# A change to a kernel

A Trainium2 kernel in raw Bass. Each change is traced through the code before it is run; then its result is given, and at the end why.

## The inputs

From the reference program:

~~~python
D_MODEL = 1024
BATCH = 1
SEQ = 512
DEPTH = 1
EPS = 1e-6
D_MIX = D_MODEL
GLA_HEADS = 4
GLA_DK = 64
GLA_DV = 128
GLA_WIDTH = GLA_HEADS * GLA_DV
GLA_QK_WIDTH = GLA_HEADS * GLA_DK
GLA_GATE_RANK = 16
GLA_GATE_NORMALIZER = 16.0
GLA_CHUNK = 64
SSD_HEADS = 8
SSD_HEAD_DIM = 64
SSD_WIDTH = SSD_HEADS * SSD_HEAD_DIM
SSD_GROUPS = 2
SSD_STATE = 64
SSD_CONV = 4
SSD_CHUNK = 128
SSD_BC_WIDTH = SSD_GROUPS * SSD_STATE
SSD_CONV_DIM = SSD_WIDTH + 2 * SSD_BC_WIDTH
IN_SIZES = (GLA_QK_WIDTH, GLA_QK_WIDTH, GLA_WIDTH, GLA_GATE_RANK, GLA_WIDTH,
            SSD_WIDTH, SSD_CONV_DIM, SSD_HEADS)
IN_TOTAL = (2 * GLA_QK_WIDTH + 2 * GLA_WIDTH + GLA_GATE_RANK
            + SSD_WIDTH + SSD_CONV_DIM + SSD_HEADS)
PEER_HEADS = 8
PEER_KEYS = 128
PEER_EXPERTS = PEER_KEYS * PEER_KEYS
PEER_TOPK = 16
PEER_DQ = 256
PEER_HALF = PEER_DQ // 2
PEER_BLOCK = 128
CHUNK = 64
D_CONV = 1024
CONV_WIDTH = 3
HEAD_DIM = 64
N_HEADS = 16
D_ATT = N_HEADS * HEAD_DIM
Q_BLOCK = 128
def setup_inputs(seed=0):
    out = dict(first_inputs(seed))
    for name, value in second_inputs(seed + 1).items():
        if name != "x":
            out[name + "_2"] = value
    return out
def setup_inputs(seed=0):
    import zlib
    import numpy as np
    out = dict(_drawn_inputs(seed))
    spreads = {}
    factors = {'conv_b_2': 4.179, 'norm_final_g_2': 2.887}
    for name, (base, spread) in spreads.items():
        noise = np.random.default_rng([zlib.crc32(name.encode()), seed]).standard_normal(out[name].shape)
        drawn = base * np.exp(spread * noise) if base else spread * noise
        out[name] = jnp.asarray(drawn.astype(out[name].dtype))
    for name, factor in factors.items():
        out[name] = (out[name] * factor).astype(out[name].dtype)
    return out
~~~

## The kernel

This version passes the check below. Parts that the changes do not touch are left out, as marked.

~~~python
from contextlib import ExitStack
import numpy as np
import concourse.bass as bass
from concourse import mybir
F32 = mybir.dt.float32
BF16 = mybir.dt.bfloat16
I32 = mybir.dt.int32
U32 = mybir.dt.uint32
ALU = mybir.AluOpType
ACT = mybir.ActivationFunctionType
AX_X = mybir.AxisListType.X
P = 128
T = 512
TB = T // P
D = 1024
KT = D // P
# ... lines 17 to 19 left out
GH, GDK, GDV, GC = 4, 64, 128, 64
# ... lines 21 to 31 left out
AH, ADH = 16, 64
EG, EPG, DE = 4, 8, 512
NE = EG * EPG
CAP = 64
PASSES = T // CAP
CW = 2048
RING = 4
# ... lines 39 to 51 left out
N_MOE = NE * 6
MOE_RING = 12
# ... lines 54 to 65 left out
C_MOE = C_WO2 + N_WO2
# ... lines 67 to 75 left out
SM_IN, SM_F, SM_R = 40, 16, EG + NE
O_IN, O_F, O_R = 0, KT * SM_IN, KT * (SM_IN + SM_F)
# ... lines 78 to 84 left out
GATE_ROW = TD
GATES = PK // 2 * P * 2 * GATE_ROW
ZERO_PARTS = 16
# ... lines 88 to 118 left out
def build_program(nc, w_all, x_in, cols_in, small_in, rows_in, out):
    ctx = ExitStack()
    with ctx:
        def sb(name, shape, dt=F32):
            return ctx.enter_context(nc.sbuf_tensor(name, shape, dt))
        def sem(name):
            return ctx.enter_context(nc.semaphore(name))
        w_st = sb("w_st", [P, RING, CW])
        w_hi = sb("w_hi", [P, RING, CW], BF16)
        w_lo = sb("w_lo", [P, RING, CW], BF16)
        res = sb("res", [P, TB, D])
# ... lines 130 to 135 left out
        ident = sb("ident", [P, P])
# ... lines 137 to 151 left out
        ps = ctx.enter_context(nc.psum_tensor("ps", [P, 8, 512], F32))
        def col(name, i=0, n=1):
            return cols[:, _cols[name] + i:_cols[name] + i + n]
        def view(at, *shape, dt=F32):
            n = int(np.prod(shape)) * (2 if dt == BF16 else 4) // 4
            assert at + n <= ARENA, (at, n)
            v = arena[:, at:at + n]
            if dt != F32:
                v = v.bitcast(dt)
            names = "abcd"[:len(shape)]
            return v.rearrange(f"p ({' '.join(names)}) -> p {' '.join(names)}",
                               **{c: s for c, s in zip(names, shape)}) if len(shape) > 1 else v
# ... lines 164 to 214 left out
        zeros = xn_flat[:, 3584:3584 + GATE_ROW]
# ... lines 216 to 272 left out
        xeT = view(6144, 2, 2, KT, CAP, dt=BF16)
# ... lines 274 to 276 left out
        hidT = view(o, DE // P, 2, CAP, dt=BF16); o += DE // P * CAP
        y_st = view(o, 2, D); o += 2 * D
        assert o <= TB * D
        y_g = view(0, TB, 2, D)
        o = TB * 2 * D
# ... lines 282 to 292 left out
        e_of = view(o, 2, TB); o += 2 * TB
        r_exp = view(o, TB, EG + 1); o += TB * (EG + 1)
        g_sum = view(o, TB); o += TB
        w_den = view(o, TB); o += TB
# ... lines 297 to 309 stand in the diff
        tok_e = view(o, 2, TB, NE); o += 2 * TB * NE
        n_rows = view(o, 1); o += 1
        n_rows_i = view(o, 1, dt=I32); o += 1
        row_i = view(o, NE + 1, dt=I32); o += NE + 1
        row_n = view(o, NE); o += NE
        tok_1 = view(o, TB); o += TB
        idx = view(o, 2, dt=I32); o += 2
        ARENA_SLOTS = 4
        after = o + ARENA_SLOTS * CW
        s_0 = view(after, TB, CAP, dt=BF16); after += TB * CAP // 2
        r_0 = view(after, TB); after += TB
# ... lines 321 to 332 stand in the diff
        r_inv = sb("r_inv", [P, 2])
        w_ld = [sem(f"w_ld{s}") for s in range(RING)]
        w_hi_done = sem("w_hi_done")
        w_lo_done = sem("w_lo_done")
# ... lines 337 to 342 left out
        res_done, ffn_ld = sem("res_done"), sem("ffn_ld")
# ... lines 344 to 372 left out
        g_zero, place_done = sem("g_zero"), sem("place_done")
# ... lines 374 to 381 left out
        rt_mm, rt_x, rt_e, rt_pick, rt_rank, rt_dest = (sem(n) for n in ("rt_mm", "rt_x", "rt_e", "rt_pick", "rt_rank", "rt_dest"))
# ... lines 383 to 386 left out
        moe_ld = w_ld + [sem(f"moe_ld{s}") for s in range(RING, MOE_RING // 2)]
        moe_mm = sem("moe_mm")
        sil_done, hid_mul, hid_hi, hid_lo, hid_tp = (sem(n) for n in ("sil_done", "hid_mul", "hid_hi", "hid_lo", "hid_tp"))
        y_low, y_out = sem("y_low"), sem("y_out")
# ... lines 391 to 396 stand in the diff
        F_QC = F_CONV + 2 * N_CONV
        F_AO = F_QC + 2 * N_QC
        f_of = lambda n: F_QC + 2 * (n - C_QC)
        G_P1, G_WOUT, G_V2, G_WO2 = 0, 3, 5, 7
# ... lines 401 to 419 left out
        PASS = N_MOE
        moe = lambda r, i, c: r * NE + 2 * i + c
        pairs_of = lambda r, i, c: r * (NE // 2) + i + c // 2
        def moe_loads(r, i, pair):
            before = C_MOE // RING if pair < RING else 0
            return 16 * (2 * (r * (PASS // MOE_RING) + i) + (before + 2))
        def wait(eng, semaphore, count):
            if not isinstance(count, int) or count > 0:
                eng.wait_ge(semaphore, count)
        def every_expert(first, step, last, looped=NE - 2):
            def one_pass(eng, r):
                first(r)
                with eng.Fori(0, looped // 2) as i:
                    for c in (1, 2):
                        step(r, i, c)
                last(r)
            return one_pass
        def more_passes(eng, one_pass, gather=None):
            eng.wait_ge(rt_dest, 1)
            with eng.If(eng.value_load(n_rows_i[0:1, 0:1], min_val=0, max_val=T) > CAP):
# ... lines 440 to 449 stand in the diff
            eng.dma_start(g_in[:, c % 2, :, :].rearrange("p j t -> p (j t)"), gate_rows[n]).then_inc(h_ld[c % 2], 16)
        NORMS = [(2, 0), (2, 1), (3, 0), (3, 1), (2, 2), (3, 2), (2, 3), (3, 3)]
        TURNED_AFTER = {(3, 1): 0, (2, 2): 1, (2, 3): 2, (3, 3): 3}
        norm_at = {n: 2 * TB + k + 1 for k, n in enumerate(NORMS)}
# ... lines 454 to 461 left out
        def _(sp):
            for tb in range(TB):
                sp.dma_start(res[:, tb, :], x_in[tb * P:(tb + 1) * P, :]).then_inc(x_ld[tb], 16)
            sp.dma_start(cols[:, :], cols_in).then_inc(cols_ld, 16)
            for n in range(RING):
                sp.dma_start(w_st[:, n, :], w_all[n]).then_inc(w_ld[n], 16)
                if n == 0:
                    sp.dma_start(small, small_in).then_inc(small_ld, 16)
            sp.dma_start(ffn_row[:, :], rows_in[4].rearrange("o (k p) -> p (o k)", p=P), allow_slow_non_contiguous=True).then_inc(ffn_ld, 16)
            with sp.Fori(1, C_MOE // RING) as i:
                for s in range(RING):
                    sp.wait_ge(w_lo_done, i * RING + (s + 1 - RING))
                    sp.dma_start(w_st[:, s, :], w_all[i * RING + s]).then_inc(w_ld[s], 16)
            def one_pass(eng, r):
                for s in range(MOE_RING):
                    if s < RING:
                        sp.wait_ge(w_lo_done, C_MOE + r * PASS + (s + 1 - RING))
                    elif not isinstance(r, int):
                        sp.wait_ge(w_lo_done, C_MOE + r * PASS + (s + 1 - MOE_RING))
                    elif s < RING + ARENA_SLOTS:
                        sp.wait_ge(mix_lo, KT)
                    elif s < MOE_RING - 2:
                        sp.wait_ge(rt_mm, 1)
                    else:
                        sp.wait_ge(pk_lo, TB)
                    sp.dma_start(moe_st[s], w_all[C_MOE + s]).then_inc(moe_ld[s // 2], 16)
                with sp.Fori(1, PASS // MOE_RING) as i:
                    for s in range(MOE_RING):
                        sp.wait_ge(w_lo_done, C_MOE + r * PASS + i * MOE_RING + (s + 1 - MOE_RING))
                        if s % 2 == 0:
# ... lines 492 to 499 stand in the diff
            sp.wait_ge(cols_ld, 16 * (1 + TB))
        @block.gpsimd
        def _(pool):
            def load_row(n):
                if n >= 2:
                    pool.wait_ge(row_used, n - 1)
                pool.dma_start(row[:, n % 2, :], rows_in[n].to_broadcast([P, D])).then_inc(row_ld[n % 2], 16)
            load_row(0)
            pool.memset(ident[:, :], 0.0)
# ... lines 509 to 513 left out
            pool.affine_select(out=ident[:, :], in_=ident[:, :], compare_op=ALU.not_equal, fill=1.0, base=0,
                               pattern=[[-1, P]], channel_multiplier=1)
            pool.affine_select(out=tri_le[:, :], in_=ones[:, :], compare_op=ALU.is_ge, fill=0.0, base=0,
# ... lines 517 to 519 left out
            pool.affine_select(out=neg_gt[:, :], in_=neg_gt[:, :], compare_op=ALU.is_ge, fill=NEG, base=0,
# ... lines 521 to 529 left out
            pool.tensor_copy(ident_b[:, :], ident[:, :]).then_inc(const_step, 1)
# ... lines 531 to 535 left out
                load_row(n)
            pool.wait_ge(tp_done, KT)
            pool.memset(zeros, 0.0).then_inc(const_step, 1)
            pool.wait_ge(const_step, 4)
            cells = gate_dram[0:GATES].rearrange("(p a x) -> p a x", p=P, x=GATE_ROW)
# ... lines 541 to 546 stand in the diff
            gate_cells = gate_dram.rearrange("(r o) -> r o", o=1)
# ... lines 548 to 554 stand in the diff
                    pool.wait_ge(u_out, 2 * n + 2 + (k % SPREAD_PER_CHUNK > 0))
                if k % (SLOTS // PARTS) == 0:
                    pool.wait_ge(place_done, k * PARTS // SLOTS + 1)
                spread(k // SLOTS + 1, k % SLOTS)
            acts = act_dram.rearrange("n p (t o) -> (n p t) o", o=1)
            values_in = w_all.rearrange("n p (j d) -> (n p j) d", j=2)
            def load_act(k):
                pool.indirect_dma_start(act_0[:, k:k + 1], None, acts,
                                        bass.IndirectOffsetOnAxis(ap=h_idx[:, k:k + 1], axis=0)).then_inc(act_ld[k // ROWS % 2], 16)
            def load_value(k):
                pool.indirect_dma_start(v_rows[k % ROWS], None, values_in,
                                        bass.IndirectOffsetOnAxis(ap=v_idx[:, k:k + 1], axis=0)).then_inc(row_in[k % ROWS], 16)
# ... lines 567 to 594 left out
            def gather(p, rows=idx):
                pool.indirect_dma_start(x_g[0:CAP, p, :, :].rearrange("p a d -> p (a d)"), None, x_dram,
                                        bass.IndirectOffsetOnAxis(ap=rows[0:CAP, p:p + 1], axis=0),
                                        bounds_check=T - 1, oob_is_err=False).then_inc(xe_ld[p], 16)
            def next_rows(i, c):
                pool.tensor_tensor(idx[0:CAP, c % 2:c % 2 + 1], row_i[0:CAP, bass.ds(2 * i + c, 1)], zero_i[0:CAP, 0:1], ALU.add)
            def gather_next(r, i, c):
                pool.wait_ge(xe_tp, 2 * moe(r, i, c) + 2)
# ... lines 603 to 605 left out
            def store(r, i, c):
                pool.wait_ge(y_out, moe(r, i, c) + 2)
                pool.dma_start(y_dram[moe(r, i, c)], y_st[0:CAP, c % 2, :]).then_inc(y_stored[c % 2], 16)
            pool.memset(row_i[:, NE:NE + 1], 0)
            def first(r):
                pool.wait_ge(rt_row, r + 1)
                if isinstance(r, int):
                    gather(1, row_i)
                else:
                    pool.tensor_tensor(idx[0:CAP, 0:2], row_i[0:CAP, 0:2], zero_i[0:CAP, :], ALU.add)
                    pool.drain()
                    gather(0)
                    gather(1)
# ... lines 619 to 621 left out
                if isinstance(r, int):
                    next_rows(0, 3)
                    gather(0)
                    pool.drain()
                else:
                    gather_next(r, 0, 2)
            def step(r, i, c):
                gather_next(r, i, c + 2)
# ... lines 630 to 646 stand in the diff
            def chunk(n):
                pe.wait_ge(w_lo_done, n + 1)
            def mm3(dst, l_hi, l_lo, r_hi, r_lo, start, stop):
                pe.matmul(dst, l_hi, r_hi, start=start, stop=False)
                pe.matmul(dst, l_hi, r_lo, start=False, stop=False)
                return pe.matmul(dst, l_lo, r_hi, start=False, stop=stop)
            def feature_tile(f, n, half, r_hi, r_lo, bank=None, cols=slice(0, T), done=True):
# ... lines 654 to 657 left out
                for kt in range(KT):
                    w = slice(half * D + kt * P, half * D + (kt + 1) * P)
                    last = mm3(dst, w_hi[:, n % RING, w], w_lo[:, n % RING, w], r_hi[:, kt, cols], r_lo[:, kt, cols],
                               kt == 0, kt == KT - 1)
                if done:
                    last.then_inc(ft_done, 1)
            def block_tiles(n, banks, l_hi, l_lo, tb, between=None):
                rows = slice(tb * P, (tb + 1) * P)
# ... lines 666 to 682 left out
            def token_tiles(n, bank, l_hi, l_lo, split=None, before=0, behind=None):
                for part in range(2):
# ... lines 685 to 687 left out
                    for tb in range(TB):
                        rows = slice(tb * P, (tb + 1) * P)
# ... lines 690 to 715 left out
            for m in range(2 * N_P1F):
                if m == 0:
                    for half in range(2):
                        pe.wait_ge(tp_lo, 4 * half + 4)
# ... lines 720 to 753 left out
            for hh in range(2):
                for c in range(NGC):
                    for j in range(2):
                        rows, t0 = slice(hh * GDK, (hh + 1) * GDK), c * GC
# ... lines 758 to 776 left out
            for j in range(2):
                for c in range(NGC):
                    rows = slice((c % 2) * GC, (c % 2 + 1) * GC)
# ... lines 780 to 786 left out
            def linear_outputs(tb):
# ... lines 788 to 790 left out
                for par in range(2):
                    rows, c = slice(par * GC, (par + 1) * GC), 2 * tb + par
# ... lines 793 to 800 left out
            def gate_rows_of(part, tb):
                rows = slice(tb * P, (tb + 1) * P)
# ... lines 803 to 866 left out
            def token_part(n, part):
                chunk(n + part)
                for tb in range(TB):
                    rows = slice(tb * P, (tb + 1) * P)
# ... lines 871 to 944 left out
            def values_of(c, tb, done=None):
                rows = slice((tb - 1) * P, tb * P)
# ... lines 947 to 979 left out
            turned = lambda blocks: pe.wait_ge(tp_lo, 3 * KT + 2 * blocks)
# ... lines 981 to 1010 left out
            def tile_between(j, step):
                tile, kt = (step // KT if j + 1 < AH // 2 else 2 + step // KT), step % KT
                n, half = (CHUNK_QK(j + 1) if tile < 2 else CHUNK_CO(j)), tile % 2
# ... lines 1014 to 1082 left out
            def turn_res(n):
                tb, half = n // 2, n % 2
                pe.wait_ge(tp_lo, 5 * KT + n - 1)
                pe.wait_ge(res_done, 2 * TB + tb + 1 if half else 2 * TB)
# ... lines 1087 to 1090 left out
            def router(tb):
                pe.wait_ge(small_done, 3)
                pe.wait_ge(tp_lo, 5 * KT + 2 * tb + 2)
                for kt in range(KT):
                    rows, w = slice(tb * P, (tb + 1) * P), slice(O_R + kt * SM_R, O_R + (kt + 1) * SM_R)
# ... lines 1096 to 1114 left out
            pe.drain().then_inc(moe_mm, RING)
# ... lines 1116 to 1140 left out
            def expert_rows(r, i, c):
                pe.wait_ge(xe_ld[c % 2], 16 * (pairs_of(r, i, c) + c % 2))
                wait(pe, xe_done, moe(r, i, c))
# ... lines 1144 to 1148 left out
            def expert_in(r, i, c, k, bank, within=None, behind=None):
                for part in range(2):
                    chunk(C_MOE + r * PASS + 12 * i + (k + part))
                    for j in range(4):
                        kt, w = part * 4 + j, slice(j * DE, (j + 1) * DE)
                        if within and kt == KT // 2:
                            pe.wait_ge(hid_mul, moe(r, i, c))
# ... lines 1156 to 1161 left out
                    last.then_inc(moe_mm, 1)
            def expert_gate(r, i, c, within=None):
                wait(pe, sil_done, moe(r, i, c))
                pe.wait_ge(xe_done, moe(r, i, c) + 1)
                expert_in(r, i, c, 6 * c - 2 if c else 0, 0, within)
            def expert_up(r, i, c, behind=None):
                wait(pe, hid_mul, moe(r, i, c))
# ... lines 1169 to 1180 left out
            def expert_down(r, i, c, k):
                pe.wait_ge(hid_lo, moe(r, i, c) + 1)
                pe.wait_ge(y_out, moe(r, i, c) + 1)
                for part in range(2):
                    chunk(C_MOE + r * PASS + 12 * i + (k + part))
                    for product in (down_both, down_rest) if part == 0 else (down_rest, down_both):
                        for j in range(2):
                            for half in range(2):
                                last = product(k, part, j, half)
                    last.then_inc(moe_mm, 1)
            def first(r):
                if isinstance(r, int):
                    expert_0_rows()
                pe.wait_ge(rt_tok, r + 1)
                for n in range(2 * TB):
                    last = pe.matmul(ps[0:CAP, 5, 0:NE], row_one[:, n // TB, n % TB, :], tok_e[:, n // TB, n % TB, :], start=n == 0, stop=n == 2 * TB - 1)
                last.then_inc(rt_sum, 1)
                if not isinstance(r, int):
# ... lines 1199 to 1201 left out
            def step(r, i, c, more=True):
                expert_gate(r, i, c, lambda: expert_hidden(r, i, c - 1))
                if more:
                    expert_rows(r, i, c + 1)
# ... lines 1206 to 1216 stand in the diff
        @block.scalar
        def _(act):
            split = [0]
            def hi(n, dst=None):
# ... lines 1221 to 1224 left out
                act.activation(dst, w_st[:, n % RING, :], ACT.Copy).then_inc(w_hi_done, 1)
            def ahead(n):
                while split[0] <= min(n + AHEAD, C_MOE - 1):
                    hi(split[0])
                    split[0] += 1
            def norm(use, tb, ready, count, src=None):
                act.wait_ge(ready, count)
                act.activation(xn[:, tb, :], res[:, tb, :] if src is None else src, ACT.Square, accum_out=ss[:, tb:tb + 1])
                act.drain()
                act.activation(sd[:, tb:tb + 1], ss[:, tb:tb + 1], ACT.Sqrt, scale=1.0 / D, bias=eps[:, :]).then_inc(sd_done, 1)
            def transposed(use, weight=None, dst=a_hi, blocks=range(TB), bank=0, banks=2):
                for n in range(2 * blocks[0], 2 * blocks[-1] + 2):
                    act.wait_ge(tp_done, KT * use + n + 1)
                    if weight is None:
                        act.activation(dst[:, (n % 2) * 4:(n % 2) * 4 + 4, (n // 2) * P:(n // 2 + 1) * P],
                                       ps[:, bank + n % banks, :].rearrange("p (k t) -> p k t", k=4), ACT.Copy).then_inc(tp_hi, 1)
                    else:
                        act.activation(dst[:, n, :], ps[:, bank + n % 2, :], ACT.Copy, scale=weight(n)).then_inc(tp_hi, 1)
# ... lines 1243 to 1252 left out
            act.activation(small_hi[:, 0:O_R], small[:, 0:O_R], ACT.Copy).then_inc(small_hi_done, 1)
# ... lines 1254 to 1256 left out
            for m in range(2 * N_P1F):
# ... lines 1258 to 1260 left out
                if m < 4:
                    act.activation(qk[:, m, :], bank, ACT.Copy, scale=GDK ** -0.5 if m < 2 else 1.0).then_inc(ft_out, 1)
                else:
                    act.activation(xbc[:, m - 4, 4:], bank, ACT.Copy).then_inc(ft_out, 1)
                if m == 2:
                    act.wait_ge(small_done, 2)
                    act.activation(small_hi[:, O_R:N_SPLIT], small[:, O_R:N_SPLIT], ACT.Copy).then_inc(small_hi_done, 1)
                if m == 0:
                    act.wait_ge(sm_done, SM_IN_AT)
                    act.activation(sm[0:SM_IN, :], ps[0:SM_IN, 2, :], ACT.Copy).then_inc(sm_out, 1)
# ... lines 1271 to 1285 left out
                if m == 5:
                    act.wait_ge(sm_done, SM_DTA)
                    act.activation(dta.rearrange("p t s h -> p (t s h)"), ps[:, 3, 0:TB * 2 * SH], ACT.Copy).then_inc(sm_out, 1)
# ... lines 1289 to 1297 left out
            def inner_rows(n):
                act.wait_ge(xt_tp, n + 1)
                dst = xt[:, n, :] if n < TB else bt.rearrange("p t n -> p (t n)")
                act.activation(dst, ps[:, 6 + n % 2, :], ACT.Copy).then_inc(xt_c, 1)
            def linear_norm(tb):
# ... lines 1303 to 1305 left out
                act.activation(o_s[:, tb % 2, :], ps[:, 4 + tb % 2, :], ACT.Copy).then_inc(gla_oc, 1)
# ... lines 1307 to 1311 left out
            for g in range(3):
                ahead(C_P1T + 2 * g)
                if g == 1:
                    for j in range(2):
                        act.wait_ge(gla_kt, j + 1)
                        act.activation(k_endT[:, j, :, :].rearrange("p t d -> p (t d)"), ps[:, 6 + j, :], ACT.Copy).then_inc(gla_ktc, 1)
# ... lines 1318 to 1323 left out
                    inner_rows(0)
                if g == 2:
                    for tb in range(TB):
                        linear_norm(tb)
# ... lines 1328 to 1334 stand in the diff
                        act.activation(xn[:, tb, (g - 1) * 512:g * 512], ps[:, tb, :], ACT.Silu).then_inc(tok_out, 1)
                    if g == 1:
                        for n in INNER_BEHIND.get((1, tb), ()):
                            inner_rows(n)
            def first_half_out(n):
                act.wait_ge(tp_done, KT + n + 1)
                act.activation(a_hi[:, n, :], ps[:, SIDE[n % 2], :], ACT.Copy, scale=col("gla_norm")).then_inc(tp_hi, 1)
# ... lines 1342 to 1351 left out
            for g in range(SG):
                last = act.activation(sc_s[:, :, g, :], ps[:, SCORE[g], :].rearrange("p (t l) -> p t l", t=TB), ACT.Copy)
# ... lines 1354 to 1374 left out
            for m in range(2 * N_QUERY):
                ahead(C_QUERY + m // 2)
                act.wait_ge(ft_done, F_QUERY + m + 1)
                act.activation(q_hi[:, m, :], ps[:, 4 + m % 4, :], ACT.Copy).then_inc(q_hi_done, 1)
            ahead(C_U - 1)
            act.drain().then_inc(u_out, 2)
            def hi_in_loop(c, arrived, done, count):
                s = (c + AHEAD) % RING
                act.wait_ge(w_ld[s], arrived)
                act.wait_ge(done, count)
                act.activation(w_hi[:, s, :], w_st[:, s, :], ACT.Copy).then_inc(w_hi_done, 1)
# ... lines 1386 to 1393 left out
            def products_hi(c):
                act.activation(h_hi[:, c % 2, :, :], h_f[:, c % 2, :, :], ACT.Copy).then_inc(h_hi_done, 1)
# ... lines 1396 to 1456 left out
            def conv_hi(j):
                act.wait_ge(cv_mul, j + 1)
                act.activation(c_hi[:, j, :], cv_s[:, j % 2, :], ACT.Copy).then_inc(cv_hi, 1)
            for j in range(KT):
                for a, dst in enumerate((cu_s, cc_s, cb_s)):
# ... lines 1462 to 1466 left out
                    act.activation(dst[:, j % 2, :], ps[:, 4 + m % 4, :], ACT.Copy).then_inc(ft_out, 1)
# ... lines 1468 to 1472 left out
            def copy_queries(j):
# ... lines 1474 to 1476 left out
                for hh in range(2):
                    rows = slice(hh * ADH, (hh + 1) * ADH)
# ... lines 1479 to 1491 left out
            def values_out(g):
                for tb in range(TB):
                    act.wait_ge(tok_done, TB * (G_V2 + g) + tb + 1)
                    act.activation(v_s[:, tb, g * 512:(g + 1) * 512], ps[:, 2 * g + tb, :], ACT.Copy).then_inc(tok_out, 1)
# ... lines 1496 to 1533 left out
            def mix_high(j):
                act.wait_ge(mix_done, j + 1)
                act.activation(m_split[:, j, 0, :], mix_s[:, j % 2, :], ACT.Copy).then_inc(mix_hi, 1)
# ... lines 1537 to 1548 left out
            def turned(n):
                act.wait_ge(tp_done, 5 * KT + n + 1)
                act.activation(a_hi[:, (n % 2) * 4:(n % 2) * 4 + 4, (n // 2) * P:(n // 2 + 1) * P],
                               ps[:, n % 2, :].rearrange("p (k t) -> p k t", k=4), ACT.Copy).then_inc(tp_hi, 1)
# ... lines 1553 to 1559 left out
            act.activation(xn[:, TB - 1, :], res[:, TB - 1, :], ACT.Copy, scale=rstd[:, TB - 1:TB]).then_inc(xn_done, 1)
            def hi_of(r, i, k):
                s = k % RING
                pair = k % MOE_RING // 2
                act.wait_ge(moe_ld[pair], moe_loads(r, i + k // MOE_RING, pair))
                act.wait_ge(moe_mm, r * PASS + 12 * i + (k + 1))
                act.activation(w_hi[:, s, :], moe_st[k % MOE_RING], ACT.Copy).then_inc(w_hi_done, 1)
            def rows_0_out():
                for half in range(2):
                    act.wait_ge(xe_tp, 4 + half + 1)
# ... lines 1570 to 1572 left out
            def rows_out(r, i, c):
                act.wait_ge(xe_tp, 2 * moe(r, i, c) + 6)
                act.activation(xeT[:, c % 2, :, :, :].rearrange("p a k t -> p a (k t)"), ps[:, 6:8, 0:KT * CAP], ACT.Copy).then_inc(xe_done, 1)
            def silu(r, i, c, k):
                wait(act, hid_mul, moe(r, i, c))
                act.wait_ge(moe_mm, r * PASS + 12 * i + (k + 2 + RING))
                act.activation(sil[0:CAP, :], ps[0:CAP, 0, :], ACT.Silu).then_inc(sil_done, 1)
            def hidden_hi(r, i, c):
                act.wait_ge(hid_tp, moe(r, i, c) + 1)
                act.activation(hidT[:, :, 0, :], ps[:, 4, 0:DE // P * CAP].rearrange("p (f t) -> p f t", t=CAP), ACT.Copy).then_inc(hid_hi, 1)
            def outputs(r, i, c, k):
                act.wait_ge(moe_mm, r * PASS + 12 * i + (k + 2 + RING))
                act.wait_ge(y_stored[c % 2], 16 * (pairs_of(r, i, c) + 1))
                act.activation(y_st[0:CAP, c % 2, :].rearrange("p (b n) -> p b n", b=2), ps[CAP:2 * CAP, 2:4, :], ACT.Copy).then_inc(y_low, 1)
            def first(r):
# ... lines 1588 to 1591 left out
                else:
# ... lines 1593 to 1595 left out
                    act.drain().then_inc(y_out, 1)
# ... lines 1597 to 1603 left out
            def step(r, i, c, more=True):
# ... lines 1605 to 1610 left out
                if more:
                    rows_out(r, i, c + 1)
                hi_of(r, i, k + 6)
                outputs(r, i, c - 1, k + 2)
                hi_of(r, i, k + 7)
# ... lines 1616 to 1624 stand in the diff
            one_pass(act, 0)
            more_passes(act, one_pass)
            for tb in range(TB):
                norm(5, tb, res_done, 3 * TB + tb + 1)
        @block.vector
        def _(dve):
            split = [0]
            def lo(n):
# ... lines 1633 to 1636 left out
                dve.tensor_tensor(lo_n, w_st[:, n % RING, :], hi_n, ALU.subtract).then_inc(w_lo_done, 1)
            def ahead(n):
                while split[0] <= min(n + AHEAD, C_MOE - 1):
                    lo(split[0])
                    split[0] += 1
            def normalise(use, tb, dst=xn, done=xn_done, src=None, at=None):
                dve.wait_ge(sd_done, at or TB * use + tb + 1)
                dve.reciprocal(rstd[:, tb:tb + 1], sd[:, tb:tb + 1])
                dve.drain()
                if tb == 0:
                    dve.wait_ge(row_ld[use % 2], 16 * (use // 2 + 1))
                dve.scalar_tensor_tensor(dst[:, tb, :], res[:, tb, :] if src is None else src, rstd[:, tb:tb + 1], row[:, use % 2, :], ALU.mult, ALU.mult).then_inc(done, 1)
                if tb == TB - 1:
                    dve.drain().then_inc(row_used, 1)
# ... lines 1651 to 1667 left out
            for half in range(2):
                rows = slice(half * GC, (half + 1) * GC)
# ... lines 1670 to 1674 left out
            for m in range(2 * N_P1F):
                ahead(C_P1F + m // 2)
                if m == 0:
                    dve.wait_ge(ffn_ld, 16)
                    routed = small[:, O_R:N_SPLIT].rearrange("p (k n) -> p k n", k=KT)
                    dve.tensor_tensor(routed, routed, ffn_row[:, :].unsqueeze(2).to_broadcast([P, KT, SM_R]), ALU.mult).then_inc(small_done, 1)
# ... lines 1681 to 1722 left out
            for hh in range(2):
                dve.wait_ge(gla_att, hh + 1)
                dve.tensor_tensor(att_s[:, hh, :, :], ps[:, 4 + hh, :].rearrange("p (c i) -> p c i", i=GC),
                                  mask64[:, :].unsqueeze(1).to_broadcast([P, 8, GC]), ALU.mult).then_inc(gla_attc, 1)
# ... lines 1727 to 1771 left out
            def weights(tb):
                for g in range(SG):
# ... lines 1774 to 1776 left out
                    dve.tensor_tensor((w_s, w_s2)[tb % 2][:, g, :].rearrange("p (j l) -> p j l", j=SJ), l_s[:, g, :].rearrange("p (j l) -> p j l", j=SJ),
                                      sc_s[:, tb, g, :].unsqueeze(1).to_broadcast([P, SJ, P]), ALU.mult).then_inc(ssd_W, 1)
# ... lines 1779 to 2074 left out
            def low_queries(j):
                dve.wait_ge(qk_hi, 2 * j + 1)
                for hh in range(2):
                    rows, others = (slice(n * ADH, (n + 1) * ADH) for n in (hh, 1 - hh))
                    last = dve.scalar_tensor_tensor(q_s[others, j % 2, hh, :], ps[rows, 6, :], ADH ** -0.5, q_s[rows, j % 2, hh, :], ALU.mult, ALU.subtract)
                last.then_inc(qk_out, 1)
            def low_keys(j):
                dve.wait_ge(qk_hi, 2 * j + 2)
                for hh in range(2):
                    rows = slice(hh * ADH, (hh + 1) * ADH)
# ... lines 2085 to 2144 left out
            def turned(n):
# ... lines 2146 to 2148 left out
            def add_half(g, tb):
                dve.wait_ge(tok_done, TB * (G_WO2 + g) + tb + 1)
                s = slice(g * 512, (g + 1) * 512)
                dve.tensor_tensor(res[:, tb, s], res[:, tb, s], ps[:, 4 * g + tb, :], ALU.add).then_inc(res_done, 1)
# ... lines 2153 to 2171 left out
            def rows_of_pass(r):
# ... lines 2173 to 2178 left out
                dve.tensor_tensor(tok_e.rearrange("p s t e -> p (s t) e"), e_one.rearrange("p s t e -> p (s t) e"),
                                  tok_now.rearrange("p s t -> p (s t)").unsqueeze(2).to_broadcast([P, 2 * TB, NE]), ALU.mult).then_inc(rt_tok, 1)
            def lo_of(r, i, k):
                s = k % RING
                dve.wait_ge(w_hi_done, r * PASS + 12 * i + (C_MOE + k + 1))
                dve.tensor_tensor(w_lo[:, s, :], moe_st[k % MOE_RING], w_hi[:, s, :], ALU.subtract).then_inc(w_lo_done, 1)
# ... lines 2185 to 2224 left out
            dve.tensor_tensor(s_0, r_0.unsqueeze(2).to_broadcast([P, TB, CAP]), iota_f[:, 1:CAP + 1].unsqueeze(1).to_broadcast([P, TB, CAP]),
                              ALU.is_equal).then_inc(rt_pick, 1)
# ... lines 2227 to 2229 left out
            for s in range(2):
                dve.tensor_tensor(e_rank[:, s, :, :], e_one[:, s, :, :], up_to, ALU.mult)
            dve.drain()
            dve.tensor_reduce(rank_f, e_rank, AX_X, ALU.add)
# ... lines 2234 to 2236 left out
            dve.tensor_scalar(blk_u[:, 0, :, :], rank_u, CAP.bit_length() - 1, None, ALU.logical_shift_right)
            dve.tensor_scalar(blk_u[:, 1, :, :], rank_u, CAP - 1, None, ALU.bitwise_and)
            dve.drain()
            dve.tensor_copy(blk_f, blk_u)
            dve.memset(now, 0.0)
            dve.drain()
            dve.tensor_tensor(row_one.rearrange("p s t c -> p (s t) c"), blk_f[:, 1, :, :].rearrange("p s t -> p (s t)").unsqueeze(2).to_broadcast([P, 2 * TB, CAP]),
                              iota_f[:, 0:CAP].unsqueeze(1).to_broadcast([P, 2 * TB, CAP]), ALU.is_equal)
            rows_of_pass(0)
            dve.tensor_tensor(r_exp, r_exp, rstd[:, 0:TB].unsqueeze(2).to_broadcast([P, TB, EG + 1]), ALU.mult).then_inc(rt_x, 1)
            lo_of(0, 0, 0)
            def late_routing():
                dve.tensor_copy(g_num, g_idx[:, :, 0])
                for s in range(2):
                    dve.tensor_copy(e_num[:, s, :], e_idx[:, :, s])
                dve.drain()
                for s in range(2):
                    dve.scalar_tensor_tensor(e_of[:, s, :], g_num, float(EPG), e_num[:, s, :], ALU.mult, ALU.add)
# ... lines 2255 to 2265 stand in the diff
                dve.scalar_tensor_tensor(w_den, r_exp[:, :, EG], 1.0, g_sum, ALU.add, ALU.mult)
                dve.drain()
# ... lines 2268 to 2273 stand in the diff
                dve.tensor_tensor(y, ps[0:CAP, 2:4, :], y, ALU.add).then_inc(y_out, 1)
            def hidden(r, i, c, k):
                dve.wait_ge(sil_done, moe(r, i, c) + 1)
                dve.wait_ge(moe_mm, r * PASS + 12 * i + (k + 2 + RING))
                dve.tensor_tensor(hid_f[0:CAP, :], sil[0:CAP, :], ps[0:CAP, 1, :], ALU.mult).then_inc(hid_mul, 1)
            def hidden_lo(r, i, c):
                dve.wait_ge(hid_hi, moe(r, i, c) + 1)
                dve.tensor_tensor(hidT[:, :, 1, :], ps[:, 4, 0:DE // P * CAP].rearrange("p (f t) -> p f t", t=CAP), hidT[:, :, 0, :], ALU.subtract).then_inc(hid_lo, 1)
            def first(r):
                if not isinstance(r, int):
                    rows_of_pass(r)
                dve.wait_ge(rt_sum, r + 1)
                dve.tensor_scalar(row_n[0:CAP, :], ps[0:CAP, 5, 0:NE], 0.0, float(NO_ROW), ALU.is_equal, ALU.mult)
                dve.drain()
                dve.scalar_tensor_tensor(row_i[0:CAP, 0:NE], ps[0:CAP, 5, 0:NE], -1.0, row_n[0:CAP, :], ALU.add, ALU.add).then_inc(rt_row, 1)
                if not isinstance(r, int):
# ... lines 2290 to 2292 left out
                if isinstance(r, int):
# ... lines 2294 to 2299 left out
            def step(r, i, c, more=True):
# ... lines 2301 to 2304 left out
                lo_of(r, i, k + 5)
                lo_of(r, i, k + 6)
                outputs_add(r, i, c - 1)
                if more:
# ... lines 2309 to 2331 stand in the diff
def _pairs(tiles):
    n = tiles.shape[0] // 2
    return tiles.reshape(n, 2, P, -1).transpose(0, 2, 1, 3).reshape(n, P, CW)
def _tokens(w):
# ... lines 2336 to 2339 left out
def _rows(v, at=0):
    out = np.zeros((P, 1), np.float32)
    out[at:at + v.shape[0], 0] = v
    return out
def lay_out(a):
    w_in = a["w_in"][0]
    ends = np.cumsum([GQK, GQK, GW, GRANK, GW, SW, XBC, SH])
    q, k, v, rank, gate, z, xbc, dt = np.split(w_in, ends[:-1], axis=1)
# ... lines 2348 to 2404 left out
~~~

## The check

Each version is built for the chip and then run in the instruction-level simulator with its race detector on. The run must end, and the outputs must be finite and agree with the reference within bounds. A version can fail by a data race, a semaphore race, a deadlock, NaN or inf, wrong values, a read of memory that it has not written, or a refusal by the build. The simulator fills memory that was never written with NaN and refuses most reads of bytes that still belong to an earlier tile.

## Change 1, to the kernel above

~~~diff
--- before.py
+++ after.py
@@ -297,13 +297,17 @@
         w_tok = view(o, 2, TB); o += 2 * TB
         e_one = view(o, 2, TB, NE); o += 2 * TB * NE
         e_any = view(o, TB, NE, dt=BF16); o += TB * NE // 2
-        e_rank = view(o, 2, TB, NE); o += 2 * TB * NE
+        e_rank = view(o, 2, TB, NE); e_second = view(o, TB, CAP); o += 2 * TB * NE
         rank_f = view(o, 2, TB); o += 2 * TB
         rank_u = view(o, 2, TB, dt=U32); o += 2 * TB
         blk_u = view(o, 2, 2, TB, dt=U32); o += 4 * TB
         blk_f = view(o, 2, 2, TB); o += 4 * TB
         e_blk = view(o, 2, TB); o += 2 * TB
-        to_y = view(o, 2, TB, dt=I32); o += 2 * TB
+        to_y = view(o, 2, 2, TB, dt=I32); o += 4 * TB
+        to_f = view(o, 2, TB); o += 2 * TB
+        to_on = view(o, 2, 2, TB); o += 4 * TB
+        sel_on = view(o, 2, TB); o += 2 * TB
+        sel_c = view(o, 2, TB, 2); o += 4 * TB
         row_one = view(o, 2, TB, CAP); o += 2 * TB * CAP
         now = view(o, 1); o += 1
         tok_now = view(o, 2, TB); o += 2 * TB
@@ -321,12 +325,16 @@
         e_eq = view(after, 2, TB, EPG); after += 2 * TB * EPG
         e_two = view(after, TB, EPG); after += TB * EPG
         tri_b = view(after, P, dt=BF16); after += P // 2
-        ones_b = view(after, P, dt=BF16)
+        ones_b = view(after, P, dt=BF16); after += P // 2
+        sel_w = view(after, TB, 2, CAP); sel_t = view(after, TB, P); after += TB * P
         moe_st = ([w_st[:, s, :] for s in range(RING)] + [view(o + s * CW, CW) for s in range(ARENA_SLOTS)]
                   + [v[:, :, :].rearrange("p k t -> p (k t)").bitcast(F32) for v in (a_hi, a_lo)]
                   + [xn_flat[:, s * CW:(s + 1) * CW] for s in range(2)])
         x_dram = nc.dram_tensor("x_dram", (T, 2 * D), BF16, kind="Internal").ap()
-        y_dram = nc.dram_tensor("y_dram", (PASSES * NE, CAP, D), F32, kind="Internal").ap()
+        y_rows = nc.dram_tensor("y_rows", (1 + PASSES * NE * CAP, D), F32, kind="Internal").ap()
+        y_dram = y_rows[1:1 + PASSES * NE * CAP].rearrange("(q r) d -> q r d", r=CAP)
+        y_first = w_st[:, :, :].rearrange("p t (s d) -> p t s d", s=2)
+        sum_banks = lambda tb: ps[:, (0, 4, 6, 2)[tb]:(0, 4, 6, 2)[tb] + 2, :]
         row = sb("row", [P, 2, D])
         n_max = sb("n_max", [P, 3])
         r_sum = sb("r_sum", [P, 4])
@@ -391,6 +399,7 @@
         y_stored = [sem(f"y_stored{p}") for p in range(2)]
         yg_ld = [sem(f"yg_ld{tb}") for tb in range(TB)]
         end_done = sem("end_done")
+        sel_done, sum_mm = sem("sel_done"), sem("sum_mm")
         F_P1 = 0
         F_QUERY = F_P1 + 2 * N_P1F
         F_CONV = F_QUERY + 2 * N_QUERY
@@ -440,10 +449,7 @@
                 with eng.Fori(1, PASSES) as r:
                     one_pass(eng, r)
                 if gather:
-                    gather(PASSES)
-            if gather:
-                with eng.Else():
-                    gather(1)
+                    gather()
         def load_experts(eng, i, c):
             n = i * 8 + c
             eng.dma_start(ga_in[:, c % 2, :, :], act_dram[n].rearrange("p (j t) -> p j t", j=2)[:, :, P:T]).then_inc(h_ld[c % 2], 16)
@@ -492,8 +498,11 @@
                             pair = (s // 2 - 2) % (MOE_RING // 2)
                             sp.wait_ge(moe_ld[pair], moe_loads(r, i if s >= 4 else i - 1, pair))
                         sp.dma_start(moe_st[s], w_all[C_MOE + i * MOE_RING + s]).then_inc(moe_ld[s // 2], 16)
+            def later_pass(eng, r):
+                sp.wait_ge(rt_dest, 2)
+                one_pass(eng, r)
             one_pass(sp, 0)
-            more_passes(sp, one_pass)
+            more_passes(sp, later_pass)
             for tb in range(TB):
                 sp.wait_ge(end_done, tb + 1)
                 sp.dma_start(out[tb * P:(tb + 1) * P, :], xn[:, tb, :]).then_inc(cols_ld, 16)
@@ -541,6 +550,7 @@
             for part in range(ZERO_PARTS):
                 pool.dma_start(cells[:, part * ZEROS:(part + 1) * ZEROS, :],
                                zeros.unsqueeze(1).to_broadcast([P, ZEROS, GATE_ROW])).then_inc(g_zero, 16)
+            pool.dma_start(y_rows[0].rearrange("(p x) -> p x", x=P), zeros[0:KT, 0:P]).then_inc(g_zero, 16)
             load_row(3)
             for r in range(2):
                 pool.dma_start(first_st[:, r, :], cols_in[:, 0:4]).then_inc(y_stored[r], 16)
@@ -548,7 +558,7 @@
             def spread(b, j):
                 pool.indirect_dma_start(gate_cells, bass.IndirectOffsetOnAxis(ap=place[:, b - 1, j:j + 1], axis=0),
                                         shared[:, b - 1, j:j + 1], None).then_inc(g_spread[b - 1], 16)
-            pool.wait_ge(g_zero, 16 * ZERO_PARTS)
+            pool.wait_ge(g_zero, 16 * (ZERO_PARTS + 1))
             for k in range((TB - 1) * SLOTS):
                 if k % SPREAD_PER_CHUNK in (0, SPREAD_PER_CHUNK // 2):
                     n = SPREAD_FROM + k // SPREAD_PER_CHUNK
@@ -630,17 +640,27 @@
                 store(r, i, c - 1)
             def last(r):
                 step(r, 0, NE - 3)
-                for e in range(NE - 3, NE):
+                store(r, 0, NE - 3)
+                if isinstance(r, int):
+                    pool.wait_ge(rt_dest, 1)
+                    for p in range(2):
+                        pool.wait_ge(y_stored[p], 16 * (NE // 2))
+                    pool.wait_ge(w_lo_done, C_MOE + PASS - MOE_RING + RING)
+                    for tb in range(TB):
+                        for s in range(2):
+                            pool.indirect_dma_start(y_first[:, tb, s, :], None, y_rows[0:1 + (NE - 2) * CAP],
+                                                    bass.IndirectOffsetOnAxis(ap=to_y[:, 0, s, tb:tb + 1], axis=0)).then_inc(yg_ld[tb], 16)
+                for e in range(NE - 2, NE):
                     store(r, 0, e)
                 for p in range(2):
                     pool.wait_ge(y_stored[p], 16 * (pairs_of(r, 0, NE) + 1))
             one_pass = every_expert(first, step, last, NE - 4)
             one_pass(pool, 0)
-            def gather_outputs(passes):
+            def gather_outputs():
                 for tb in range(TB):
                     for s in range(2):
-                        pool.indirect_dma_start(y_g[:, tb, s, :], None, y_dram[0:passes * NE].rearrange("q r d -> (q r) d"),
-                                                bass.IndirectOffsetOnAxis(ap=to_y[:, s, tb:tb + 1], axis=0)).then_inc(yg_ld[tb], 16)
+                        pool.indirect_dma_start(y_g[:, tb, s, :], None, y_rows,
+                                                bass.IndirectOffsetOnAxis(ap=to_y[:, 1, s, tb:tb + 1], axis=0)).then_inc(yg_ld[tb], 16)
             more_passes(pool, one_pass, gather_outputs)
         @block.tensor
         def _(pe):
@@ -1206,11 +1226,23 @@
                 expert_down(r, i, c - 1, 6 * c)
                 expert_up(r, i, c)
             def last(r):
+                if isinstance(r, int):
+                    pe.wait_ge(rt_dest, 1)
+                    for tb in range(TB):
+                        turned = pe.transpose(ps[:, 5, tb * P:(tb + 1) * P], sel_w[:, tb, :, :].rearrange("p x c -> p (x c)"), ident[:, :])
+                    turned.then_inc(sum_mm, 1)
                 step(r, 0, NE - 1, more=False)
                 pe.wait_ge(hid_mul, moe(r, 0, NE - 1) + 1)
                 pe.matmul(ps[:, 6, 0:CAP], ident_b[0:CAP, 0:P], ident_b[0:CAP, 0:CAP], start=True, stop=True)
                 expert_hidden(r, 0, NE - 1)
                 expert_down(r, 0, NE - 1, 6 * NE - 2)
+                if isinstance(r, int):
+                    pe.wait_ge(sel_done, 1)
+                    pe.wait_ge(y_out, moe(r, 0, NE - 1) + 2)
+                    for tb in range(TB):
+                        for half in range(2):
+                            product = pe.matmul(sum_banks(tb)[:, half, :], sel_t[:, tb, :], y_st[:, 0, half * 512:(half + 1) * 512], start=True, stop=True)
+                        product.then_inc(sum_mm, 1)
             one_pass = every_expert(first, step, last)
             one_pass(pe, 0)
             more_passes(pe, one_pass)
@@ -1328,7 +1360,7 @@
                 for tb in range(TB):
                     act.wait_ge(tok_done, TB * (G_P1 + g) + tb + 1)
                     if (g, tb) == (2, TB - 1):
-                        act.wait_ge(g_zero, 16 * ZERO_PARTS)
+                        act.wait_ge(g_zero, 16 * (ZERO_PARTS + 1))
                     if g == 0:
                         act.activation(vT[:, tb, :], ps[:, tb, :], ACT.Copy).then_inc(tok_out, 1)
                     else:
@@ -1616,9 +1648,16 @@
                 if more:
                     hi_of(r, i, k + 8)
             def last(r):
+                if isinstance(r, int):
+                    act.wait_ge(sum_mm, 1)
+                    act.activation(sel_t.rearrange("p t c -> p (t c)"), ps[:, 5, :], ACT.Copy).then_inc(sel_done, 1)
                 step(r, 0, NE - 1, more=False)
                 hidden_hi(r, 0, NE - 1)
-                outputs(r, 0, NE - 1, PASS - 2)
+                if isinstance(r, int):
+                    act.wait_ge(moe_mm, r * PASS + PASS + RING)
+                    act.activation(y_st[CAP:2 * CAP, 0, :].rearrange("p (b n) -> p b n", b=2), ps[0:CAP, 2:4, :], ACT.Copy).then_inc(y_low, 1)
+                else:
+                    outputs(r, 0, NE - 1, PASS - 2)
             one_pass = every_expert(first, step, last)
             for k in range(AHEAD):
                 hi_of(0, 0, k)
@@ -2255,11 +2294,14 @@
                 dve.drain()
                 dve.scalar_tensor_tensor(e_blk, blk_f[:, 0, :, :], float(NE), e_of, ALU.mult, ALU.add)
                 dve.drain()
-                dve.scalar_tensor_tensor(to_y, e_blk, float(CAP), blk_f[:, 1, :, :], ALU.mult, ALU.add)
+                dve.scalar_tensor_tensor(to_f, e_blk, float(CAP), blk_f[:, 1, :, :], ALU.mult, ALU.add)
+                dve.tensor_scalar(to_on[:, 0, :, :], e_blk, NE - 2.5, None, ALU.is_le)
+                dve.tensor_scalar(to_on[:, 1, :, :], e_blk, NE - 0.5, None, ALU.is_ge)
+                dve.drain()
+                for part in range(2):
+                    dve.scalar_tensor_tensor(to_y[:, part, :, :], to_f, 1.0, to_on[:, part, :, :], ALU.add, ALU.mult)
                 dve.wait_ge(rt_all, 1)
                 dve.tensor_reduce(n_rows, ps[:, 4, 0:NE], AX_X, ALU.max)
-                dve.drain()
-                dve.tensor_copy(n_rows_i, n_rows).then_inc(rt_dest, 1)
                 dve.wait_ge(rt_e, 1)
                 dve.tensor_reduce(g_sum, r_exp[:, :, 0:EG], AX_X, ALU.add)
                 dve.drain()
@@ -2268,6 +2310,21 @@
                 dve.reciprocal(w_tok[:, 0, :], w_den)
                 dve.drain()
                 dve.tensor_tensor(w_tok[:, 1, :], w_tok[:, 0, :], r_exp[:, :, EG], ALU.mult)
+                dve.drain()
+                dve.scalar_tensor_tensor(sel_on, blk_f[:, 0, :, :], 0.0, w_tok, ALU.is_equal, ALU.mult)
+                dve.drain()
+                dve.tensor_tensor(sel_c.rearrange("p s t x -> p (s t) x"), e_one.rearrange("p s t e -> p (s t) e")[:, :, NE - 2:NE],
+                                  sel_on.rearrange("p s t -> p (s t)").unsqueeze(2).to_broadcast([P, 2 * TB, 2]), ALU.mult)
+                dve.drain()
+                spread = lambda s, x: sel_c[:, s, :, x:x + 1].to_broadcast([P, TB, CAP])
+                second = e_second
+                for x in range(2):
+                    dve.tensor_tensor(sel_w[:, :, x, :], row_one[:, 0, :, :], spread(0, x), ALU.mult)
+                    dve.tensor_tensor(second, row_one[:, 1, :, :], spread(1, x), ALU.mult)
+                    dve.drain()
+                    dve.tensor_tensor(sel_w[:, :, x, :], sel_w[:, :, x, :], second, ALU.add)
+                    dve.drain()
+                dve.tensor_copy(n_rows_i, n_rows).then_inc(rt_dest, 1)
             def outputs_add(r, i, c):
                 dve.wait_ge(y_low, moe(r, i, c) + 1)
                 y = y_st[0:CAP, c % 2, :].rearrange("p (b n) -> p b n", b=2)
@@ -2309,23 +2366,45 @@
                     lo_of(r, i, k + 7)
                 hidden(r, i, c, k + 4)
                 lo_of(r, i, k + 8 if more else k + 7)
+            def add_rows(rows, tb, count):
+                dve.wait_ge(yg_ld[tb], count)
+                dve.scalar_tensor_tensor(res[:, tb, :], rows[:, tb, 0, :], w_tok[:, 0, tb:tb + 1], res[:, tb, :], ALU.mult, ALU.add)
+                dve.drain()
+                return dve.scalar_tensor_tensor(res[:, tb, :], rows[:, tb, 1, :], w_tok[:, 1, tb:tb + 1], res[:, tb, :], ALU.mult, ALU.add)
+            def add_sums(tb):
+                dve.wait_ge(sum_mm, tb + 2)
+                both = res[:, tb, :].rearrange("p (b n) -> p b n", b=2)
+                return dve.tensor_tensor(both, both, sum_banks(tb), ALU.add)
             def last(r):
                 step(r, 0, NE - 1, more=False)
                 hidden_lo(r, 0, NE - 1)
-                outputs_add(r, 0, NE - 1)
+                if isinstance(r, int):
+                    for tb in range(2):
+                        add_rows(y_first, tb, 32)
+                    dve.wait_ge(y_low, moe(r, 0, NE - 1) + 1)
+                    y = y_st[CAP:2 * CAP, 0, :].rearrange("p (b n) -> p b n", b=2)
+                    dve.tensor_tensor(y, ps[CAP:2 * CAP, 2:4, :], y, ALU.add).then_inc(y_out, 1)
+                    for tb in range(2, TB):
+                        rows_added = add_rows(y_first, tb, 32)
+                    rows_added.then_inc(rt_dest, 1)
+                    dve.drain()
+                else:
+                    outputs_add(r, 0, NE - 1)
             one_pass = every_expert(first, step, last)
             one_pass(dve, 0)
-            more_passes(dve, one_pass)
+            with dve.If(dve.value_load(n_rows_i[0:1, 0:1], min_val=0, max_val=T) > CAP):
+                for tb in range(TB):
+                    add_sums(tb)
+                dve.drain()
+                with dve.Fori(1, PASSES) as r:
+                    one_pass(dve, r)
+                for tb in range(TB):
+                    add_rows(y_g, tb, 64).then_inc(res_done, 1)
+            with dve.Else():
+                for tb in range(TB):
+                    add_sums(tb).then_inc(res_done, 1)
             for tb in range(TB):
-                dve.wait_ge(yg_ld[tb], 32)
-                for s in range(2):
-                    last = dve.scalar_tensor_tensor(res[:, tb, :], y_g[:, tb, s, :], w_tok[:, s, tb:tb + 1], res[:, tb, :], ALU.mult, ALU.add)
-                    if s == 0:
-                        dve.drain()
-                last.then_inc(res_done, 1)
-                if tb:
-                    normalise(5, tb - 1, done=end_done)
-            normalise(5, TB - 1, done=end_done)
+                normalise(5, tb, done=end_done)
 def _features(w):
     n = w.shape[1] // P
     return w.reshape(KT, P, n, P).transpose(2, 1, 0, 3).reshape(n, P, D)
~~~

### Trace

1. Hunks in order.
 - Views: `e_second` over `e_rank`; `to_y` doubled; `to_f`, `to_on`, `sel_on`, `sel_c` new; `sel_w` and `sel_t` on one address; `y_rows` in DRAM with an extra row 0; `y_first` over `w_st`; `sum_banks` gives pairs 0-1, 4-5, 6-7, 2-3.
 - Semaphores `sel_done`, `sum_mm`; `more_passes` loses its Else.
 - SP: `later_pass` waits `rt_dest` 2.
 - Pool: one more DMA on `g_zero`, both waits raised to 17 DMAs; `last` gathers into `y_first`; the final gather uses `to_y` part 1.
 - PE: four transposes to bank 5, later eight matmuls.
 - ACT: bank 5 to `sel_t`; expert 31's half goes to `y_st[CAP:2 * CAP, 0, :]`.
 - DVE: new indices, selection weights, `rt_dest` moved and raised twice, `add_rows`, `add_sums`, its own If/Else.

2. Sizes. `e_second` is 4*64 = 256 words, and `e_rank` is 2*4*32 = 256, dead after the reduce into `rank_f`. `to_y` is 2*2*4 = 16 words, matching `4 * TB`. `sel_w` and `sel_t` are 512 words each. `o` grows by 56 words and `after` by a further 512 plus `ones_b`. ARENA is left out, so the total cannot be formed.

3. Zero row. `y_rows[0]` becomes [8, 128], and the source is `zeros[0:KT, 0:P]`. GATE_ROW is TD, whose value is left out; the slice needs at least 128 columns. It comes after `const_step` 4. After it, ACT first overwrites flat column 3584 of xn at (2, TB-1), behind `16 * (ZERO_PARTS + 1)`. Pool also waits for all 17 DMAs, so row 0 has landed long before any gather.

4. Indices. Block 0, expert 29, slot 63 gives 29*64+63+1 = 1920; the source has 1+30*64 = 1921 rows, so it is the last legal row. Experts 30 and 31 of block 0 fail both `<= 29.5` and `>= 31.5`, so both gathers take row 0 for them. Later blocks start at e_blk 32 and pass only the second test. Largest index is 8*32*64 = 16384, legal in `y_rows`. Drains separate `e_blk`, `to_f`/`to_on` and `to_y`; `rt_dest` follows on DVE.

5. Have experts 0..29 landed before the first gather? The `first_st` DMAs give each `y_stored` 16. Pool's steps cover c = 1..28 and then 29, storing c-1, and `store(r, 0, NE - 3)` adds expert 29. Each parity has 15 stores: 16+240 = 256, exactly `16 * (NE // 2)`. No later store is issued yet, so only complete counts meet it.

6. Is `w_st` free then? The wait is C_MOE+192-12+4 = C_MOE+184, meaning low halves through chunk 183. Ring slots 0..3 last hold chunks 180..183, and `lo_of` waits for the matching high half, so both readers are finished. SP's pass-0 loop ends at chunk 191 without reloading slots 0..3. In pass 1 SP would reload them, and `sp.wait_ge(rt_dest, 2)` holds it until the last `add_rows` read completes.

7. Expert 31's stale store. `store(r, 0, 31)` sends `y_st[0:CAP, 1, :]`, still expert 29's rows, to `y_dram[31]`. By step 4 nothing reads those rows; the store only completes the count to 16+16*16 = 272 for both parities. Harmless.

8. Does the early wait in ACT deadlock? ACT waits `sum_mm` 1 after its step 30; PE raises it at the head of `last`, after its step 30. From `outputs(r, 0, NE - 1, PASS - 2)` and the PE argument `6 * c`, ACT's k is 6c-2, so its step 30 prepares chunks to 6*30+6 = 186. `hi_of` 186 needs `moe_mm` 187, which is chunk 182 consumed. The chunk numbers for `expert_up` are left out, but gate and down at step 30 lie within 178..181 and the next gate begins at 184, so PE's step 30 reaches 183. No step-30 work of PE needs ACT's `last`. The call to `late_routing` is left out; it is not among the printed lines after the pass, and its waits `rt_all` and `rt_e` do not involve PE's `last`.

9. Bank 5. Earlier occupant: `ps[0:CAP, 5, 0:NE]`, read by DVE in `first`. PE waits `rt_dest` 1, whose call position is unprinted, but `gather` by `rt_row` already precedes expert 29's data by then. ACT's read of bank 5 finishes before `sel_done`, which PE awaits before `sum_banks(1)` writes banks 4-5. `sel_t` overwrites `sel_w` only after `sum_mm` 1, when all transposes have completed; the TensorE skill page says matmuls complete in program order.

10. Other sum banks. `y_out` starts at 1 by the counts, reaches 32 after expert 30 and 33 after expert 31; PE waits 33. Before that increment DVE has run `hidden` (bank 1, with bank 0 behind `sil_done`), `hidden_lo` (bank 4) and the add from banks 2-3; ACT's copies precede `y_low` 32. Banks 6-7 were read before `xe_done`. DVE then reads pair tb at `sum_mm` tb+2, while PE writes other pairs. Pass 1's first matmul waits `rt_tok` 2, which DVE raises after `add_sums`.

11. Arithmetic. Transposed row x*64+slot holds the weight of a token at expert 30+x. `y_st[0:64, 0]` is expert 30 and `y_st[64:128, 0]` is expert 31, low plus high product. `sel_on` masks later blocks. Stationary [128, 128] and moving [128, 512] fp32 fit one bank. The total equals gather plus sum, each pair counted once. The x = 0 and x = 1 trips each drain before reusing `second`.

12. Empty slots: can 0 times a bad row poison the sum? The gather with `bounds_check=T - 1` skips empty slots, leaving old bytes of `x_g`. Formerly such rows were never fetched; now the matmul multiplies them by zero, so they must be finite. `x_g`'s allocation and any clear are left out. The existing code already reads all CAP rows, so a never-written byte would have tripped the old version, but stale finite-or-not bytes cannot be settled here. This stays open.

13. Tail. `rows_added` raises `rt_dest` to 2, then `dve.drain()`; `n_rows_i` was written much earlier, so `value_load` is ordered by that drain. Either branch raises `res_done` four times. In many-pass runs `yg_ld` reaches 64, both sets. `add_rows` drains between its two updates, and the drain after tb = 3 precedes `add_sums`.

14. Weighing. No printed line gives a race, a stuck wait or a wrong index. The riskiest new access is the gather into `w_st`, closed by `pool.wait_ge(w_lo_done, C_MOE + PASS - MOE_RING + RING)`. What remains is non-finite stale rows meeting zero weights, and the arena total, both resting on unprinted lines. A pass is expected, with NaN the likeliest alternative.

Verdict before the run: it passes the check (chance of passing: 72 in 100).

### Result

The version passed the check. It also gave the right result on a Trainium2 chip.

## Why change 1 passed

A near version failed with a data race:

~~~text
RaceCondition: Single-core race (core 0)
READ(res) without proper synchronization with prior op WRITE(res) which is DVE instruction #2590, but this READ is only synchronized with DVE instructions through #2589.
Prior Instruction I-19812 : DVE TensorScalarPtr out=[dt.float32@res_set+3072:[[4096, 128], [1, 1024]]] in=[dt.float32@w_st_set+7168:[[8192, 128], [1, 1024]], dt.float32@arena_set+8583:[[19712, 128], [1, 1]], dt.float32@res_set+3072:[[4096, 128], [1, 1024]]] op0=AluOpType.mult reverse0=False op1=AluOpType.add reverse1=False apply_transpose=False is_tensor_scalar_addr=False is_scalar_tensor_tensor=True is_tensor_tensor_scan=False negate_second_output=False  update:S[rt_dest]++1
[cut]
~~~

From that version to this one:

~~~diff
--- before.py
+++ after.py
@@ -2388,4 +2388,5 @@
                         rows_added = add_rows(y_first, tb, 32)
                     rows_added.then_inc(rt_dest, 1)
+                    dve.drain()
                 else:
                     outputs_add(r, 0, NE - 1)
~~~

The easiest place to break is the seam between the gathered sums and the matmul sums. `add_rows` drains only between its two updates, so nothing inside it follows the second one. For tb = 3 that second update writes `res[:, 3, :]`, and later `add_sums(3)` reads the same words. The added `dve.drain()` after `rows_added.then_inc(rt_dest, 1)` orders them in both branches of the `If`.

The near version differs in that line alone. Its message names the write exactly: `res_set+3072` is 3*1024, `w_st_set+7168` is 3*2048+1024 (tb 3, s = 1), and it updates `rt_dest`. The READ is cut off; likely it is `add_sums(TB - 1)`. SP waits for that `rt_dest` count but DVE never does, and `add_sums` waits only on PE's `sum_mm`, so neither orders the pair.

The rule comes from the message and the Vector engine page: program order on DVE does not make a read after write safe. That page also measured that one intervening DVE op removed the stale read. Three `add_sums` calls stand in between here, so harm on a chip from the near version is doubtful, and no run of it there is shown. The version with the drain did pass on a chip.

The trace in hindsight. The forecast was right. Step 13 decided it: "the drain after tb = 3 precedes `add_sums`" is the line whose removal races. Step 14 ranked the gather into `w_st` as riskiest; its wait does close that access, but the near run broke at the drain. Recounted: 1920 of 1921 rows, 16384, 256, 272, C_MOE+184, 56 words, `moe_mm` 187, `y_out` 33, `sum_mm` 2 to 5, `yg_ld` 64. Steps 2, 8, 9 and 12 rested partly on left-out lines. The result settles the arena total, the late routing's placement and, for the inputs run, the finite stale rows of step 12.

To carry over. When a kernel splits an in-place accumulation on VectorE into two loops, check that the last write of the first loop is followed by a drain, or by a semaphore wait on DVE that proves that write complete, before the second loop reads the same tile; an increment that only another engine waits for does not by itself order it.
